# A change to a kernel

A Trainium2 kernel in Tile. Each change is traced through the code before it is run; then its result is given, and at the end why.

## The inputs

From the reference program:

~~~python
D_MODEL = 1024
BATCH = 1
SEQ = 512
DEPTH = 1
GDN_HEADS = 8
GDN_DK = 128
GDN_DV = 128
GDN_CONV = 4
GDN_CHUNK = 64
FOX_HEADS = 8
FOX_DH = 128
FOX_BLOCK = 128
D_FF = 4 * D_MODEL
EPS = 1e-6
GDN_QK_W = GDN_HEADS * GDN_DK
GDN_V_W = GDN_HEADS * GDN_DV
FOX_W = FOX_HEADS * FOX_DH
IN_SPLITS = (GDN_QK_W, GDN_QK_W, GDN_V_W, GDN_V_W, GDN_HEADS, GDN_HEADS,
             FOX_W, FOX_W, FOX_W, FOX_HEADS, D_MODEL, D_MODEL)
N_IN = sum(IN_SPLITS)
kernel_name = "hybrid_gdn_fox_gated_merge_block"
_drawn_inputs = setup_inputs
def setup_inputs(seed: int = 0) -> dict:
    key = jax.random.key(seed)
    ks = jax.random.split(key, 20)
    f32 = jnp.float32
    def nrm(k, shape, fan_in):
        return jax.random.normal(k, shape, f32) * (fan_in ** -0.5)
    def gain(k, shape):
        return 1.0 + 0.02 * jax.random.normal(k, shape, f32)
    dt = jnp.exp(jax.random.uniform(ks[5], (DEPTH, GDN_HEADS), f32,
                                    minval=float(np.log(1e-3)), maxval=float(np.log(1e-1))))
    return {
        "x": jax.random.normal(ks[0], (BATCH, SEQ, D_MODEL), f32),
        "norm_mix_g": gain(ks[1], (DEPTH, D_MODEL)),
        "w_in": nrm(ks[2], (DEPTH, D_MODEL, N_IN), D_MODEL),
        "gdn_conv_w": nrm(ks[3], (DEPTH, GDN_CONV, 2 * GDN_QK_W + GDN_V_W), GDN_CONV),
        "gdn_a_log": jnp.log(jax.random.uniform(ks[4], (DEPTH, GDN_HEADS), f32, minval=1.0, maxval=16.0)),
        "gdn_dt_bias": dt + jnp.log(-jnp.expm1(-dt)),
        "gdn_norm_g": gain(ks[6], (DEPTH, GDN_DV)),
        "fox_q_norm_g": gain(ks[7], (DEPTH, FOX_DH)),
        "fox_k_norm_g": gain(ks[8], (DEPTH, FOX_DH)),
        "fox_f_bias": jax.random.uniform(ks[9], (DEPTH, FOX_HEADS), f32, minval=2.0, maxval=6.0),
        "w_proj_gdn": nrm(ks[10], (DEPTH, GDN_V_W, D_MODEL), GDN_V_W),
        "w_proj_fox": nrm(ks[11], (DEPTH, FOX_W, D_MODEL), FOX_W),
        "w_out": nrm(ks[12], (DEPTH, D_MODEL, D_MODEL), D_MODEL),
        "norm_mlp_g": gain(ks[13], (DEPTH, D_MODEL)),
        "w_up": nrm(ks[14], (DEPTH, D_MODEL, D_FF), D_MODEL),
        "w_down": nrm(ks[15], (DEPTH, D_FF, D_MODEL), D_FF),
    }
def setup_inputs(seed=0):
    import zlib
    import numpy as np
    out = dict(_drawn_inputs(seed))
    spreads = {}
    factors = {'norm_mix_g': 4.378,
     'gdn_norm_g': 8.0,
     'fox_q_norm_g': 8.0,
     'fox_k_norm_g': 8.0,
     'norm_mlp_g': 12.158}
    for name, (base, spread) in spreads.items():
        noise = np.random.default_rng([zlib.crc32(name.encode()), seed]).standard_normal(out[name].shape)
        drawn = base * np.exp(spread * noise) if base else spread * noise
        out[name] = __import__('jax').numpy.asarray(drawn.astype(out[name].dtype))
    for name, factor in factors.items():
        out[name] = (out[name] * factor).astype(out[name].dtype)
    return out
~~~

## The kernel

This version passes the check below. Parts that the changes do not touch are left out, as marked.

~~~python
from contextlib import ExitStack
import concourse.bass as bass
import concourse.tile as tile
from concourse import mybir
from concourse.masks import (make_causal_mask, make_identity,
                             make_lower_triangular, make_upper_triangular)
F32 = mybir.dt.float32
F32R = mybir.dt.float32r
AF = mybir.ActivationFunctionType
ALU = mybir.AluOpType
AX = mybir.AxisListType
PSUM = bass.MemoryType.PSUM
DRAM = bass.MemoryType.DRAM
P = 128
T = 512
D = 1024
KT = D // P
H = 8
NCH = T // P
EPS = 1e-6
NPG = 53
NACC = 12
NB21 = 2
LA_MLP = 3
LA_RAW_MLP = 5
PER_UNIT = 2
PIN = (400, 400, 0)
NMM = 3
NZX = 5
DC = 2
NWARM = 10
NZ1 = 5
LA_NEW = 7
LA_RAW = 3
LA_SPLIT = 2
INV_STEP = 2500
def hybrid_block(tc, a, out):
    nc = tc.nc
    ctx = ExitStack()
    cp = ctx.enter_context(tc.tile_pool(name="cp", bufs=1))
    pgp = ctx.enter_context(tc.tile_pool(name="pgp", bufs=NPG))
    wraw = ctx.enter_context(tc.tile_pool(name="wraw", bufs=3))
    whl = ctx.enter_context(tc.tile_pool(name="whl", bufs=4))
    smp = ctx.enter_context(tc.tile_pool(name="smp", bufs=8))
    drp = ctx.enter_context(tc.tile_pool(name="drp", bufs=1, space=DRAM))
    mix = ExitStack()
    cm = mix.enter_context(tc.tile_pool(name="cm", bufs=1))
    rwp = mix.enter_context(tc.tile_pool(name="rwp", bufs=3))
    fxp = mix.enter_context(tc.tile_pool(name="fxp", bufs=2))
    fox = ExitStack()
    psx = ExitStack()
    pmm = psx.enter_context(tc.tile_pool(name="pmm", bufs=NMM, space=PSUM))
    pat = psx.enter_context(tc.tile_pool(name="pat", bufs=8 - NMM, space=PSUM))
    n_names = [0]
    def nm(s):
        n_names[0] += 1
        return f"{s}_{n_names[0]}"
    TAGS = {"junk": 2, "proj": 4}
    TAGS_OF = {"relu": "proj", "z": "proj", "sg": "proj", "sq": "junk"}
    FOX_TAGS = ("bias", "p", "pTs")
    def page(dt=F32, s="pg"):
        if s in FOX_TAGS:
            return fxp.tile([P, T], dt, tag=s, name=nm(s))
        tag = TAGS_OF.get(s, s)
        if tag in TAGS:
            return pgp.tile([P, T], dt, tag=tag, name=nm(s), bufs=TAGS[tag])
        return pgp.tile([P, T], dt, tag="pg", name=nm(s))
    KEEP = ("ones", "expo", "ident", "c_norm_mlp_g", "rs_h", "ss_h")
    def const(shape, s, dt=F32):
        return (cp if s in KEEP else cm).tile(shape, dt, tag=s, name=s)
    def small(n, s="sm"):
        return smp.tile([P, n], F32, tag="sm", name=nm(s))
    def mmps(s="mm"):
        return pmm.tile([P, T], F32, tag="mm", name=nm(s))
    def atps(s="at"):
        return pat.tile([P, T], F32, tag="at", name=nm(s))
    def v3(ap, n):
        return ap.rearrange("p (a b) -> p a b", a=n)
    def bc(ap, n):
        return ap.unsqueeze(2).to_broadcast(list(ap.shape) + [n])
    def cs(c):
        return slice(c * P, (c + 1) * P)
    mm = nc.tensor.matmul
    vec, act, pool = nc.vector, nc.scalar, nc.gpsimd
    def transposes(src, s):
        pt = atps(s)
        for c in range(NCH):
            nc.tensor.transpose(pt[:, cs(c)], src[:, cs(c)], ident)
        return pt
    tasks = []
    def tick():
        for t in list(tasks):
            try:
                next(t)
            except StopIteration:
                tasks.remove(t)
    def finish(*which):
        while any(t in tasks for t in which):
            tick()
    def start(gen):
        tasks.append(gen)
        return gen
    seq = [("w_ab", 0)] + [("w_z", i) for i in range(NZ1)]
    NC, NSUB = 4, 2
    NF = 3
    FOX = [("w_f", 0, p, s_) for s_ in range(NSUB) for p in ("P1", "P2")]
    for c in range(NF):
        FOX += [(w, c_, p, s_) for w, c_, p in (
            ("w_f", c, "P5"), ("w_f", c + 1, "P2"), ("w_z", NZ1, ""), ("w_f", c, "P3"), ("w_f", c, "P6"),
            ("w_f", c + 1, "P1"), ("w_z", NZ1 + 1, ""), ("w_f", c, "P7"), ("w_z", NZ1 + 2, ""), ("w_f", c, "P4"))
            for s_ in range(NSUB) if (w == "w_f" and c_ < NF) or (w == "w_z" and c == NF - 1 and s_ == 0)]
    ORDER = ("P1", "P2", "P5", "P3", "P6", "P7", "P4")
    MLP = [("w_o", 0, p, s_) for p, s_ in (("P1", 0), ("P2", 0), ("P1", 1), ("P2", 1))]
    MLP += [(w, 0, p, s_) for w, ps in (("w_o", ORDER[2:]), ("w_u", ORDER[:2])) for p in ps for s_ in range(NSUB)]
    for c in range(NC):
        more = c + 1 < NC
        MLP += [(w, c_, p, s_) for w, c_, p in (
            ("w_u", c, "P5"), ("w_d", c - 1 if more else -1, "P4"), ("w_u", c, "P3"), ("w_u", c, "P6"), ("w_u", c, "P7"),
            ("w_u", c, "P4"), ("w_d", c, "P1"), ("w_d", -1 if more else c - 1, "P4"), ("w_d", c, "P2"), ("w_d", c, "P5"),
            ("w_u", c + 1, "P1"), ("w_d", c, "P3" if more else "P6"), ("w_d", c, "P6" if more else "P3"),
            ("w_u", c + 1, "P2"), ("w_d", c, "P7")) for s_ in range(NSUB) if 0 <= c_ < NC]
    MLP += [("w_d", NC - 1, "P4", s_) for s_ in range(NSUB)]
    FACTOR = {"P1": (0, None), "P2": (3, None), "P5": (1, "P1"), "P6": (2, "P5"), "P3": (2, None), "P7": (1, "P3"),
              "P4": (3, "P6")}
    seq += [(p, (w, c, s_)) if p else (w, c) for w, c, p, s_ in FOX]
    for g, nme in enumerate(("w_ga", "w_gb")):
        seq += [("w_gdn", g * 12 + i) for i in range(12)] + [(nme, i) for i in range(KT)]
    seq += [("w_pf", i) for i in range(KT)] + [("w_pg", i) for i in range(KT)]
    seq += [(p, (w, c, s_)) for w, c, p, s_ in MLP]
# ... lines 130 to 132 left out
    fresh = [wraw, fox.enter_context(tc.tile_pool(name="fraw", bufs=3)),
             fox.enter_context(tc.tile_pool(name="fraw2", bufs=NB21))]
    def load(n):
        nme, i = seq[n]
        if nme in FACTOR:
            w, c, s_ = i
            q, old = FACTOR[nme]
            if old is None:
                raw = fresh[2 if nme == "P2" else s_].tile([P, D], F32, tag="raw", name=nm("draw"))
                nc.sync.dma_start(raw, a[w][c, q, s_])
            else:
                raw = factors[old, i]
                assert seq.index((old, i)) < len(units)
                nc.gpsimd.dma_start(raw, a[w][c, q, s_], accum_op=ALU.add)
            factors[nme, i] = raw
            raws[n] = raw, [slice(0, D)]
            return
        w = 256 if nme == "w_ab" else D
        raw = wraw.tile([P, D], F32, tag="raw", name=nm("raw"))
        cuts = [slice(0, 512), slice(512, D)] if 0 < n < 3 else [slice(0, w)]
        for c in cuts:
            nc.sync.dma_start(raw[:, c], a[nme][i][:, c])
        raws[n] = raw, cuts
    def prefetch_raw(n):
        for m in range(pos[0], min(len(seq), n)):
            if m not in raws:
                load(m)
    def prefetch_new(n):
        for m in range(pos[0], min(len(seq), n)):
            if m not in raws and seq[m][0] in FACTOR and FACTOR[seq[m][0]][1] is None and fresh:
                load(m)
    def prefetch_split(n):
        while len(units) < min(len(seq), n):
            raw, cuts = raws[len(units)]
            hi = whl.tile([P, D], F32R, tag="hi", name=nm("hi"))
            if not units:
                h3 = v3(hi[:, 0:512], KT)
                r3 = v3(raw[:, 0:256], KT)
                act.copy(h3[:, :, 0:32], r3)
                vec.tensor_tensor(h3[:, :, 32:64], r3, h3[:, :, 0:32].bitcast(F32), op=ALU.subtract)
                units.append((hi, None))
                continue
            lo = whl.tile([P, D], F32R, tag="lo", name=nm("lo"))
            for c in cuts:
                act.copy(hi[:, c], raw[:, c])
                vec.tensor_tensor(lo[:, c], raw[:, c], hi[:, c].bitcast(F32), op=ALU.subtract)
            units.append((hi, lo))
    def unit(nme):
        n = pos[0]
        assert seq[n][0] == nme, (seq[n], nme)
        pos[0] += 1
        prefetch_raw(n + 1 + LA_RAW)
        prefetch_new(n + 1 + LA_NEW)
        prefetch_split(n + 1 + LA_SPLIT)
        return units[n]
    def dense(nme, rhi, rlo, cols=P, more=False):
        hi, lo = unit(nme)
        ps = mmps()
        o = ps[:cols, :]
        for k in range(KT):
            if more and k == KT // 2:
                tick()
            w = hi[:, k * cols:(k + 1) * cols]
            mm(o, w, rhi(k), start=(k == 0), stop=False)
            mm(o, w, rlo(k), start=False, stop=False)
        tick()
        for k in range(KT):
            mm(o, lo[:, k * cols:(k + 1) * cols], rhi(k), start=False, stop=(k == KT - 1))
        return ps
    def split(src, scale=None, dst=None):
        hi, lo = dst or (page(F32R, "hi")[:, :], page(F32R, "lo")[:, :])
        if scale is None:
            act.copy(hi, src)
            vec.tensor_tensor(lo, src, hi.bitcast(F32), op=ALU.subtract)
        else:
            act.activation(hi, src, AF.Copy, scale=scale)
            vec.scalar_tensor_tensor(lo, src, scale, hi.bitcast(F32),
                                     op0=ALU.mult, op1=ALU.subtract)
        return hi, lo
    ones = const([P, P], "ones")
    vec.memset(ones, 1.0)
    warm = const([P, 1], "warm")
    act.copy(warm, ones[:, 0:1])
    expo = const([P, 16], "expo")
    vec.memset(expo, -0.5)
# ... lines 218 to 222 left out
    def small_in(name, shape, eng=None):
        t = const(shape, "c_" + name)
        (eng or nc.sync).dma_start(t, a[name])
        return t
    def small_row(name, n):
        t = const([P, n], "c_" + name)
        nc.sync.dma_start(t, a[name].partition_broadcast(P))
        return t
    mix_g = small_in("norm_mix_g", [P, KT], nc.gpsimd)
    xt = [page(s="x") for _ in range(KT)]
    for k in range(KT):
        nc.sync.dma_start(xt[k], a["xT"][k])
        if k < 2:
            prefetch_raw(2 + k)
# ... lines 237 to 240 left out
    convw = small_in("conv", [P, 24, 4])
    gdn_g = small_in("gdn_norm_g", [P, 1])
    fq_g = small_in("fox_q_norm_g", [P, 1])
    fk_g = small_in("fox_k_norm_g", [P, 1])
# ... lines 245 to 254 left out
    for b in range(4):
        act.copy(blk_id[b * 32:(b + 1) * 32, :], ident[b * 32:(b + 1) * 32, b * 32:(b + 1) * 32])
    fqs = const([P, 1], "fqs")
    pool.tensor_scalar(fqs, fq_g, float(P) ** -0.5, None, op0=ALU.mult)
    def rsq(dst, src):
        pool.tensor_tensor(dst, src, expo[:, 0:src.shape[-1]], op=ALU.pow)
    def sumsq(sqs):
        pss = atps("ss")
        for c in range(NCH):
            mm(pss[:, c * 64:(c + 1) * 64], sqs[:, cs(c)], ones[:, 0:64], start=True, stop=True)
        return pss
    def inv_rms(pss, rs, rb):
        for c in range(NCH):
            vec.tensor_scalar(rs[:, c:c + 1], pss[:, c * 64:c * 64 + 1], 1.0 / D, EPS, op0=ALU.mult, op1=ALU.add)
        rsq(rs, rs)
        yield
        prb = atps("rb")
        for c in range(NCH):
            mm(prb[:, cs(c)], rs[:, c:c + 1].to_broadcast([P, P]), ident, start=True, stop=True)
        act.copy(rb, prb)
    uhi, ulo = [page(F32R, "uhi") for _ in range(KT)], [page(F32R, "ulo") for _ in range(KT)]
    rs = const([P, NCH], "rs")
    rb = const([P, T], "rb")
    def xh(k):
        return xs[k][0]
    def xl(k):
        return xs[k][1]
    def uh(k):
        return uhi[k][:, :]
    def ul(k):
        return ulo[k][:, :]
    xs = []
    spots = [page(F32R, tag)[:, :] for _ in range(2) for tag in FOX_TAGS]
    sqs = page(s="proj")
    for k in range(KT):
        xs.append(split(xt[k], mix_g[:, k:k + 1], dst=spots[2 * k:2 * k + 2] if k < 3 else None))
        if k < 2:
            prefetch_split(2 + k)
        sq = page(s="sq") if k else sqs
        act.activation(sq, xt[k], AF.Square)
        if k:
            vec.tensor_tensor(sqs, sqs, sq, op=ALU.add)
    first = [unit("w_ab"), unit("w_z"), unit("w_z")]
    fps = [mmps() for _ in first]
# ... lines 299 to 302 left out
        for (hi, lo), o in zip(first[1:], fps[1:]):
# ... lines 304 to 306 left out
    pss = sumsq(sqs)
    def normalise():
        for k in range(KT):
            vec.scalar_tensor_tensor(xt[k], xt[k], mix_g[:, k:k + 1], rb, op0=ALU.mult, op1=ALU.mult)
            split(xt[k], dst=(uh(k), ul(k)))
            if k % 2:
                yield
    beta = const([P, NCH, H], "beta")
    gf = const([P, NCH, 16], "gf")
    ghi = const([P, NCH, 8], "ghi", F32R)
    glo = const([P, NCH, 8], "glo")
    kds = const([P, NCH, H], "kds")
    dec = const([P, NCH, H], "dec")
    nbe = const([P, NCH, H], "nbe")
    cc = const([P, NCH, H], "cc")
    rowd = drp.tile([3, NCH, H, P], F32, tag="rowd", name="rowd")
    def rowc(t):
        return t[:, :].unsqueeze(1).to_broadcast([P, NCH, H])
    def gates(ps):
        abT = page(s="abT")
        act.copy(abT[:64, :], ps[:64, :])
        yield from inv_rms(pss, rs, rb)
        start(normalise())
        yield
        pt = atps("abt")
        for c in range(NCH):
            mm(pt[:, c * 32:(c + 1) * 32], abT[:64, cs(c)], blk_id[0:64, :], start=True, stop=True)
        ab = const([P, NCH, 32], "ab")
        vec.tensor_tensor(ab, v3(pt[:, 0:NCH * 32], NCH), bc(rs[:, :], 32), op=ALU.mult)
        act.activation(beta, ab[:, :, 8:16], AF.Exp, scale=-1.0)
        aexp = const([P, H], "aexp")
        act.activation(aexp, alog, AF.Exp)
        yy = const([P, NCH, 16], "yy")
        vec.tensor_tensor(yy[:, :, 0:8], ab[:, :, 0:8], rowc(dtb), op=ALU.add)
        vec.tensor_tensor(yy[:, :, 8:16], ab[:, :, 16:24], rowc(fbias), op=ALU.add)
        vec.tensor_scalar(yy[:, :, 8:16], yy[:, :, 8:16], -1.0, None, op0=ALU.mult)
        ee = const([P, NCH, 16], "ee")
        vec.scalar_tensor_tensor(ee, yy, -1.0, yy, op0=ALU.mult, op1=ALU.min)
        act.activation(ee, ee, AF.Exp)
        yield
        vec.tensor_scalar(beta, beta, 1.0, None, op0=ALU.add)
        vec.reciprocal(beta, beta)
        zz = const([P, NCH, 16], "zz")
        vec.tensor_scalar(zz, ee, 2.0, None, op0=ALU.add)
        vec.reciprocal(zz, zz)
        vec.tensor_tensor(zz, zz, ee, op=ALU.mult)
        vec.tensor_tensor(ee, zz, zz, op=ALU.mult)
# ... lines 354 to 357 left out
        vec.scalar_tensor_tensor(pp, pp, 1.0, zz, op0=ALU.add, op1=ALU.mult)
        vec.tensor_scalar(yy, yy, 0.0, None, op0=ALU.max)
        vec.scalar_tensor_tensor(gf, pp, 2.0, yy, op0=ALU.mult, op1=ALU.add)
        vec.scalar_tensor_tensor(gf[:, :, 0:8], gf[:, :, 0:8], -1.0, rowc(aexp), op0=ALU.mult, op1=ALU.mult)
        vec.tensor_scalar(gf[:, :, 8:16], gf[:, :, 8:16], -1.0, None, op0=ALU.mult)
        act.copy(ghi, gf[:, :, 0:8])
        vec.tensor_tensor(glo, gf[:, :, 0:8], ghi[:, :, :].bitcast(F32), op=ALU.subtract)
        yield
# ... lines 366 to 382 left out
        yield
        pt = atps("rowsT")
        nc.tensor.transpose(pt[:96, 0:P], rows[:, :, :, :].rearrange("p k c h -> p (k c h)"), ident)
        rowsT = const([96, P], "rowsT")
        vec.tensor_copy(rowsT, pt[:96, 0:P])
        nc.sync.dma_start(rowd[:, :, :, :].rearrange("k c h t -> (k c h) t"), rowsT)
        vec.tensor_tensor(kds, tot[:, :, 0:8], cum[:, :, 0:8], op=ALU.subtract)
        act.activation(kds, kds, AF.Exp)
        act.activation(dec, tot[:, :, 0:8], AF.Exp)
        vec.scalar_tensor_tensor(nbe, beta, -1.0, rows[:, 0], op0=ALU.mult, op1=ALU.mult)
    def row_tile(src, v=None):
        t = rwp.tile([P, T], F32, tag="row", name=nm("row"))
        nc.sync.dma_start(v3(t[:, :], NCH) if v else t, src)
        return t
    def row_page(kind, h):
        return row_tile(rowd[kind, :, h, :].partition_broadcast(P), True)
    G = 4
    NI = G * NCH
    B = 32
    ssqa = const([P, NCH, H], "ssqa")
    omd = drp.tile([H, P, T], F32, tag="omd", name="omd")
    obd = drp.tile([H, P, T], F32, tag="obd", name="obd")
    def uppers(shape=(P, NCH, P)):
        return upper[:, :].unsqueeze(1).to_broadcast(list(shape))
    spent = []
    def decays(g, box, after=None):
        while after is not None and after in tasks:
            yield
        hs = range(g * G, g * G + G)
        brs = {}
        for p in range(0, G, DC):
            while any(h not in spent for h in hs[:p]):
                yield
            pds = {}
            for h in hs[p:p + DC]:
                pds[h] = atps("D")
                for j, gg in enumerate((ghi[:, :, :].bitcast(F32), glo)):
                    gu = page(F32R, "gu")
                    pool.tensor_tensor(v3(gu[:, :], NCH), uppers(), bc(gg[:, :, h], P), op=ALU.mult)
                    mm(pds[h], slow, gu, start=(j == 0), stop=(j == 1))
                yield
            for h in hs[p:p + DC]:
                em = emp.tile([P, T], F32, tag="em", name=nm("em"))
                act.activation(em, pds[h], AF.Exp)
                box[h] = [em]
            yield
            for h in hs[p:p + DC]:
                em = box[h][0]
                pool.tensor_tensor(v3(em[:, :], NCH), v3(em[:, :], NCH), uppers(), op=ALU.mult)
                br = row_page(1, h)
                yield
                eb = emp.tile([P, T], F32, tag="em", name=nm("eb"))
                pool.tensor_tensor(eb, em, br, op=ALU.mult)
                box[h].append(eb)
                yield
    def project(h, j):
        ps = dense("w_gdn", uh, ul)
        cw = convw[:, h * 3 + j, :]
        y = page(s="conv")
        act.activation(y, ps, AF.Copy, scale=cw[:, 3:4])
        for i in (2, 1, 0):
            s = 3 - i
            vec.scalar_tensor_tensor(y[:, s:], ps[:, :T - s], cw[:, i:i + 1], y[:, s:],
                                     op0=ALU.mult, op1=ALU.add)
        act.activation(y, y, AF.Silu)
        return y
    def head(h, AT, q, k, v, box, res):
        pk = transposes(k, "ktm")
        junk = page(s="junk")
        act.activation(junk, pk, AF.Square)
        sk = small(8, "ssk")
        vec.tensor_reduce(sk[:, 0:4], v3(junk[:, :], NCH), axis=AX.X, op=ALU.add)
        vec.tensor_scalar(sk[:, 0:4], sk[:, 0:4], EPS, None, op0=ALU.add)
        rsq(sk[:, 4:8], sk[:, 0:4])
        kn = page(s="kn")
        vec.tensor_tensor(v3(kn[:, :], NCH), v3(pk[:, :], NCH), bc(sk[:, 4:8], P), op=ALU.mult)
        yield
        pq = transposes(q, "qtm")
        junk = page(s="junk")
        act.activation(junk, pq, AF.Square)
        vec.tensor_reduce(ssqa[:, :, h], v3(junk[:, :], NCH), axis=AX.X, op=ALU.add)
        yield
        pv = transposes(v, "vtm")
        vb = page(s="vb")
        vec.tensor_tensor(v3(vb[:, :], NCH), v3(pv[:, :], NCH), bc(beta[:, :, h], P), op=ALU.mult)
        pk2 = transposes(kn, "kT")
        kT = page(s="kT")
        act.copy(kT, pk2)
        yield
        while len(box.get(h, ())) < 2:
            yield
        em, eb = box[h]
        pkk = atps("kk")
        for c in range(NCH):
            mm(pkk[:, cs(c)], kT[:, cs(c)], kT[:, cs(c)], start=True, stop=True)
        hi_ = h % G
        vec.tensor_tensor(AT[:, hi_ * NCH:(hi_ + 1) * NCH, :].rearrange("p a b -> p (a b)"), pkk, eb, op=ALU.mult)
        er = row_page(0, h)
        pool.tensor_tensor(v3(kn[:, :], NCH), v3(kn[:, :], NCH), bc(kds[:, :, h], P), op=ALU.mult)
        yield
        pkq = atps("kq")
        for c in range(NCH):
            mm(pkq[:, cs(c)], kT[:, cs(c)], q[:, cs(c)], start=True, stop=True)
        am = page(s="am")
        vec.tensor_tensor(am, pkq, em, op=ALU.mult)
        pool.tensor_tensor(q, q, er, op=ALU.mult)
        res[hi_] = (kT, q, kn, vb, am)
        spent.append(h)
    HB = B // 2
    x_id = const([P, B * HB], "x_id")
    def invert(AT):
# ... lines 494 to 498 left out
        E_ = sbp.tile([P, B * B], F32, tag="sub", name=nm("E"))
        vec.transpose(E_[:, :].rearrange("p (c d i) -> p c d i", c=B, d=2),
                      dg[:, :].rearrange("p (i c) -> p c i", i=NI).unsqueeze(2).to_broadcast([P, B, 2, NI]))
        X_ = page(s="X")
# ... lines 503 to 507 left out
        for j in range(B - 1):
            r, n = B - 1 - j, j // 2 + 1
            tmp = smp.tile([P, 144], F32, tag="tmp", name=nm("tmp"), bufs=2)
# ... lines 511 to 521 left out
        XT = page(s="XT")
# ... lines 523 to 525 left out
        X2 = sbp.tile([P, NI, 64], F32, tag="sub", name=nm("X2"))
        pool.memset(X2[0:32, :, 32:64], 0.0)
        act.copy(X2[0:32, :, 0:32], Xd3[0:32, :, :])
        act.copy(X2[32:64, :, 32:64], Xd3[32:64, :, :])
        yield
        qs = page(s="Q")
        for p in range(2):
            b0, b1 = bl[2 * p], bl[2 * p + 1]
            pq = atps("Qp")
            for i in range(NI):
                mm(pq[b1, i * B:(i + 1) * B], AT[b0, i, b1], Xd3[b0, i, :], start=True, stop=True)
            (vec.tensor_copy if p else act.copy)(qs[b1, :], pq[b1, :])
        for b in range(4):
            act.copy(AT[bl[b], :, bl[b]], XT3[bl[b], :, :])
        yield
        for p in range(2):
# ... lines 542 to 567 left out
    def scan(g, AT, hd):
        st = None
        for c in range(NCH):
            s = cs(c)
            if c > 0:
                pw = atps("w")
                for i in range(G):
                    mm(pw[:, cs(i)], hd[i][0][:, s], st[:, cs(i)], start=True, stop=True)
                for i in range(G):
                    r = hd[i][3][:, s]
                    vec.scalar_tensor_tensor(r, pw[:, cs(i)], nbe[:, c, g * G + i:g * G + i + 1], r,
                                             op0=ALU.mult, op1=ALU.add)
                yield
            pv = atps("v")
            for i in range(G):
                mm(pv[:, cs(i)], AT[:, i * NCH + c, :], hd[i][3][:, s], start=True, stop=True)
            vn = page(s="vn")
            act.copy(vn, pv)
            yield
            if c < NCH - 1:
                pS = atps("S")
                for i in range(G):
                    mm(pS[:, cs(i)], hd[i][2][:, s], vn[:, cs(i)], start=True, stop=True)
                sn = page(s="st")
                if c == 0:
                    vec.tensor_copy(sn, pS)
                else:
                    for i in range(G):
                        vec.scalar_tensor_tensor(sn[:, cs(i)], st[:, cs(i)], dec[:, c, g * G + i:g * G + i + 1],
                                                 pS[:, cs(i)], op0=ALU.mult, op1=ALU.add)
            po = atps("o")
            for i in range(G):
                if c > 0:
                    mm(po[:, cs(i)], hd[i][1][:, s], st[:, cs(i)], start=True, stop=False)
                mm(po[:, cs(i)], hd[i][4][:, s], vn[:, cs(i)], start=(c == 0), stop=True)
            om = page(s="om")
            act.copy(om, po)
            junk = page(s="junk")
            act.activation(junk, om, AF.Square)
            if c < NCH - 1:
                st = sn
            yield
            so = small(12, "sso")
            vec.tensor_reduce(so[:, 0:4], v3(junk[:, :], G), axis=AX.X, op=ALU.add)
            vec.tensor_scalar(so[:, 4:8], ssqa[:, c, g * G:(g + 1) * G], EPS, EPS * P * P, op0=ALU.add, op1=ALU.mult)
            vec.tensor_tensor(so[:, 0:4], so[:, 0:4], so[:, 4:8], op=ALU.add)
            vec.tensor_scalar(so[:, 0:4], so[:, 0:4], 1.0 / P, None, op0=ALU.mult)
            rsq(so[:, 8:12], so[:, 0:4])
            pool.tensor_tensor(v3(om[:, :], G), v3(om[:, :], G), bc(so[:, 8:12], P), op=ALU.mult)
            nc.sync.dma_start(omd[g * G:(g + 1) * G, :, s].rearrange("h p e -> p h e"), v3(om[:, :], G))
    def group_chain(g, AT, hd, heads):
        while any(t in tasks for t in heads):
            yield
        yield from invert(AT)
        yield from scan(g, AT, hd)
    def gdn_group(g, box):
        AT = atp.tile([P, NI, P], F32, tag="AT", name=nm("AT"))
        hd = [None] * G
        hts = []
        for i in range(G):
            h = g * G + i
            ys = []
            for j in range(3):
                ys.append(project(h, j))
                tick()
            hts.append(start(head(h, AT, *ys, box, hd)))
        return start(group_chain(g, AT, hd, hts))
    fox_qk, fox_v = {}, {}
    foxd = drp.tile([3, NCH, P, T], F32, tag="foxd", name="foxd")
    def load_heads(h):
        for kept, n, of in ((fox_qk, h // 2, {2: 1, 3: 2}), (fox_v, h // G, {1: 0})):
            if n in of and n not in kept:
                kept[n] = [page(s="fqk") for _ in range(NCH)]
                for tb in range(NCH):
                    nc.sync.dma_start(kept[n][tb], foxd[of[n], tb])
    def fox_worker():
        done = 0
        while done < H:
            h = done
            done += 1
            hh = h % 2
            if not hh:
                if h >= G:
                    load_heads(h)
                    yield
                    yield
                qk, vt = fox_qk[h // 2], fox_v[h // G]
                sq = small(32, "fss")
                for tb in range(NCH):
                    junk = page(s="junk")
                    act.activation(junk, qk[tb], AF.Square)
                    vec.tensor_reduce(sq[:, 4 * tb:4 * tb + 4], v3(junk[:, :], 4), axis=AX.X, op=ALU.add)
                vec.tensor_scalar(sq[:, 0:16], sq[:, 0:16], 1.0 / P, EPS, op0=ALU.mult, op1=ALU.add)
                rsq(sq[:, 16:32], sq[:, 0:16])
                for tb in range(NCH):
                    t = v3(qk[tb][:, :], 4)
                    pool.tensor_tensor(t, t, bc(sq[:, 16 + 4 * tb:20 + 4 * tb], P), op=ALU.mult)
            nr = row_page(2, h)
            yield
# ... lines 667 to 679 left out
            for step in range(NCH + 2):
                i = step
                if i < NCH:
# ... lines 683 to 691 left out
                    sm = small(4, "fsm")
                    pt = page(s="p")
                    vec.tensor_tensor_reduce(out=pt[:, :n], in0=psc[:, :n], in1=bias[:, :n], scale=1.0,
                                             scalar=-3.0e38, op0=ALU.add, op1=ALU.max, accum_out=sm[:, 0:1])
                    vec.tensor_scalar(sm[:, 1:2], sm[:, 0:1], -1.0, None, op0=ALU.mult)
                    act.activation(pt[:, :n], pt[:, :n], AF.Exp, bias=sm[:, 1:2], accum_out=sm[:, 2:3])
                    st[i] = [pt, sm]
                i = step - 1
                if 0 <= i < NCH:
                    n = (i + 1) * P
                    pt, sm = st[i]
                    vec.reciprocal(sm[:, 3:4], sm[:, 2:3])
                    vec.tensor_scalar(pt[:, :n], pt[:, :n], sm[:, 3:4], None, op0=ALU.mult)
                    pT = atps("pT")
                    for c in range(i + 1):
                        nc.tensor.transpose(pT[:, cs(c)], pt[:, cs(c)], ident)
                    pTs = page(s="pTs")
                    act.copy(pTs[:, :n], pT[:, :n])
                    st[i] = pTs
                i = step - 2
                if 0 <= i < NCH:
                    if po is None:
                        po = atps("fo")
                    for c in range(i + 1):
                        mm(po[:, cs(i)], vt[c][:, cs(h % G)], st[i][:, cs(c)], start=(c == 0), stop=(c == i))
                yield
            o = page(s="ob")
            act.copy(o, po)
            nc.sync.dma_start(obd[h], o)
    gt = start(gates(fps[0]))
    tick()
    tick()
    zd = drp.tile([H, P, T], F32, tag="zd", name="zd")
    def zstore(h, ps):
        z = page(s="proj")
        if h < NZX:
            vec.tensor_tensor(z, ps, rb, op=ALU.mult)
            ps = z
        act.activation(z, ps, AF.Silu)
        nc.sync.dma_start(zd[h], z)
    def zgate(h):
        if h < 2:
            ps = fps[1 + h]
        elif h < NZX:
            ps = dense("w_z", xh, xl)
        else:
            ps = dense("w_z", uh, ul)
        zstore(h, ps)
        tick()
    for h in range(NZ1):
        zgate(h)
    finish(*tasks)
    def of_half(pg_, f):
        return pg_[:, f * 256:(f + 1) * 256]
    class Pinned:
        def __init__(self, eng, pinned):
            self.eng, self.pinned = eng, pinned
        def __getattr__(self, op):
            f = getattr(self.eng, op)
            return (lambda *args, **kw: tc.keep_in_program_order(f(*args, **kw))) if self.pinned[0] else f
    pins = [False], [False], [False]
    pvec, pact, ppe = [Pinned(eng, pin) for eng, pin in zip((vec, act, nc.tensor), pins)]
    later = []
    SUMS = (("P5", "a"), ("P5", "b"), ("P6", "a"), ("P3", "a"), ("P3", "b"), ("P6", "b"), ("P7", "a"), ("P7", "b"),
            ("P4", "a"), ("P4", "b"))
    def of_pages(pages):
        return lambda part, f, t: pages[part][:, f * 256 + t * P:f * 256 + (t + 1) * P]
    def tokens_product(p, s_, form, ps, first):
        whi, wlo = units[pos[0] - 1]
        for t in range(2):
            for f in range(2):
                wh, wl = whi[:, f * T:(f + 1) * T], wlo[:, f * T:(f + 1) * T]
                shi, slo = form(0, f, t), form(1, f, t)
                last = s_ == NSUB - 1 and f == 1
                ppe.matmul(ps[t], shi, wh, start=first and s_ == 0 and f == 0, stop=False, skip_group_check=True)
                ppe.matmul(ps[t], slo, wh, start=False, stop=False, skip_group_check=True)
                ppe.matmul(ps[t], shi, wl, start=False, stop=last, skip_group_check=True)
    def add_task(acc, ps, op):
        pvec.tensor_tensor(acc, acc, ps, op=op)
    def cost(task):
        f, *args = task
        if f is count:
            return 0
        return 0 if f is form_task and args[2] in ("P1", "P2", "P4") and args[4] == "a" else 1
    def next_task():
        f, *args = later.pop(0)
        f(*args)
    def new_units(n, la):
        new = range(len(units), min(len(seq), n + 1 + la))
        for m in new:
            hi, lo = whl.tile([P, D], F32R, tag="hi", name=nm("hi")), whl.tile([P, D], F32R, tag="lo", name=nm("lo"))
            pact.copy(hi, raws[m][0])
            units.append((hi, lo))
        return new
    def new_lows(new):
        for m in new:
            hi, lo = units[m]
            pvec.tensor_tensor(lo, raws[m][0], hi[:, :].bitcast(F32), op=ALU.subtract)
    psx.close()
    pfx = psx.enter_context(tc.tile_pool(name="pfx", bufs=2, space=PSUM))
    def fxps(tag):
        return pfx.tile([P, T], F32, tag=tag, name=nm("fx"))
    fx_x, fx_forms = {}, {}
    def fox_form(p, s_, step):
        def q(i, j):
            return [xt[4 * s_ + 2 * j + f][:, i * 256:(i + 1) * 256] for f in range(2)]
        def x_of(p):
            return [of_half(fx_x[p, s_], f) for f in range(2)]
        if step == "a":
            x = fx_x[p, s_] = page(s="fs")
            a_, op, b_ = {"P5": lambda: (q(1, 0), ALU.subtract, q(1, 1)), "P6": lambda: (x_of("P5"), ALU.subtract, q(0, 0)),
                          "P3": lambda: (q(0, 1), ALU.add, x_of("P6")), "P7": lambda: (q(0, 0), ALU.subtract, q(1, 0))}[p]()
            for f in range(2):
                pvec.tensor_tensor(of_half(x, f), a_[f], b_[f], op=op)
            hi = page(F32R, "fsh")
            pact.copy(hi, x)
            fx_forms[p, s_] = [hi]
        else:
            hi, = fx_forms[p, s_]
            lo = page(F32R, "fsl")
            pvec.tensor_tensor(lo, fx_x[p, s_], hi[:, :].bitcast(F32), op=ALU.subtract)
            fx_forms[p, s_].append(lo)
    def fox_factor(p, s_):
        at = {"P1": (0, 0), "P2": (0, 1), "P4": (1, 1)}.get(p)
        if not at:
            while len(fx_forms.get((p, s_), ())) < 2:
                next_task()
            return of_pages(fx_forms[p, s_])
        i, j = at
        return lambda part, f, t: (uhi, ulo)[part][4 * s_ + 2 * j + f][:, cs(2 * i + t)]
# ... lines 822 to 826 left out
    FX_TAG = {"P1": "U{}", "P2": "V", "P5": "W", "P3": "W", "P6": "U{}", "P7": "U{}", "P4": "U{}"}
    FX_TO = {"P1": (0, 0, ALU.add), "P2": (0, 0, ALU.add), "P5": (1, 1, ALU.add), "P3": (0, 1, ALU.add),
             "P6": (0, 1, ALU.subtract), "P7": (1, 1, ALU.subtract), "P4": (1, 0, ALU.add)}
    def fox_evict(c, p, t, ps):
        i, l, op = FX_TO[p]
        acc = fx_out.setdefault((c, i, l), {})
        if t not in acc:
            acc[t] = page(s="fqk")
            pact.copy(acc[t], ps)
            return
        pvec.tensor_tensor(acc[t], acc[t], ps, op=op)
    def fox_done(c, i, l):
        for t in range(2):
            tb = 2 * i + t
            acc = fx_out[c, i, l][t]
            if (c, l) == (0, 0) or (c, l) == (0, 1):
                fox_qk.setdefault(l, [None] * NCH)[tb] = acc
            elif (c, l) == (1, 0):
                fox_v.setdefault(0, [None] * NCH)[tb] = acc
            else:
                nc.sync.dma_start(foxd[0 if c == 1 else 1 + l, tb], acc)
    pins[2][0] = True
    evicted = []
    adds = {}
    for k, (w, c, p, s_) in enumerate(FOX):
# ... lines 852 to 854 left out
        used = 0
        for f, *args in evicted:
            f(*args)
            used += f is fox_evict
        evicted = []
        new_lows(new)
        prefetch_raw(n + 1 + LA_RAW_MLP)
        prefetch_new(n + 1 + LA_NEW)
        if w == "w_z":
            ps = fxps("V")
            hi, lo = units[n]
            for k in range(KT):
                ppe.matmul(ps, hi[:, cs(k)], uh(k), start=(k == 0), stop=False)
                ppe.matmul(ps, hi[:, cs(k)], ul(k), start=False, stop=False)
            for k in range(KT):
                ppe.matmul(ps, lo[:, cs(k)], uh(k), start=False, stop=(k == KT - 1))
            evicted = [(zstore, c, ps)]
            continue
        form = fox_factor(p, s_)
        while later and used < PER_UNIT:
            used += 1
            next_task()
        tag = FX_TAG[p].format(c % 2)
        first = p in ("P1", "P2", "P5")
        if first and s_ == 0:
            fx_bank[c, tag] = [fxps(tag), fxps(tag)]
        ps = fx_bank[c, tag]
        tokens_product(p, s_, form, ps, first)
        if s_ == NSUB - 1:
            i, l, op = FX_TO[p]
            evicted = [(fox_evict, c, p, t, ps[t]) for t in range(2)]
            adds[c, i, l] = adds.get((c, i, l), 0) + 1
            if adds[c, i, l] == (1 if (i, l) == (1, 0) else 2):
                evicted.append((fox_done, c, i, l))
    for f, *args in evicted:
        f(*args)
    assert not later
    pins[2][0] = False
    psx.close()
    fox.close()
    del fresh[:]
    pmm = psx.enter_context(tc.tile_pool(name="pmm2", bufs=NMM, space=PSUM))
    pat = psx.enter_context(tc.tile_pool(name="pat2", bufs=8 - NMM, space=PSUM))
    atp = mix.enter_context(tc.tile_pool(name="atp", bufs=1))
    sbp = mix.enter_context(tc.tile_pool(name="sbp", bufs=1))
    emp = mix.enter_context(tc.tile_pool(name="emp", bufs=4))
    box = {}
    start(decays(0, box))
    fw = start(fox_worker())
    ch0 = gdn_group(0, box)
    start(decays(1, box, ch0))
    gad = drp.tile([KT, P, T], F32, tag="gad", name="gad")
    for h in range(H):
        ps = dense("w_ga", uh, ul, more=True)
        sg = page(s="proj")
        act.copy(sg, ps)
        nc.sync.dma_start(gad[h], sg)
        tick()
    finish(ch0)
    ch1 = gdn_group(1, box)
    def lst(ts_, j):
        return lambda k: ts_[k][j]
    oa, sga, sgb = [], [], []
    def gate_gdn():
        zs = []
        for h in range(H):
            z = page(s="z")
            nc.sync.dma_start(z, zd[h])
            zs.append(z)
            if h % 4 == 3:
                yield
        for h in range(H):
            while h >= G and ch1 in tasks:
                yield
            om = row_tile(omd[h])
            yield
            pt = transposes(om, "omT")
            vec.scalar_tensor_tensor(zs[h], pt, gdn_g, zs[h], op0=ALU.mult, op1=ALU.mult)
            oa.append(split(zs[h]))
            yield
    gg = start(gate_gdn())
    for n in range(KT):
        ps = dense("w_gb", uh, ul)
        sg = page(s="sgb")
        act.copy(sg, ps)
        sgb.append(sg)
        tick()
    finish(fw)
    for n in range(KT):
        act.activation(sgb[n], sgb[n], AF.Sigmoid)
    obs = [split(row_tile(obd[h])) for h in range(H)]
    for n in range(KT):
        ps = dense("w_pf", lst(obs, 0), lst(obs, 1))
        vec.tensor_tensor(sgb[n], ps, sgb[n], op=ALU.mult)
        if n >= KT // 2:
            for h in (2 * n - KT, 2 * n - KT + 1):
                sga.append(page(s="sga"))
                nc.sync.dma_start(sga[h], gad[h])
        tick()
    finish(gg)
    for n in range(KT):
        act.activation(sga[n], sga[n], AF.Sigmoid)
    mix.close()
    fresh[:] = [wraw, ctx.enter_context(tc.tile_pool(name="draw", bufs=3)),
                ctx.enter_context(tc.tile_pool(name="draw2", bufs=NB21))]
    accp = ctx.enter_context(tc.tile_pool(name="accp", bufs=NACC))
    def accpage(s):
        return accp.tile([P, T], F32, tag="acc", name=nm(s))
    def quarters(s):
        return [{(i, j): page(s=s) for j in range(2) for i in range(2)} for _ in range(NSUB)]
    def form_task(q, res, p, s_, steps):
        if "a" in steps:
            x = {"P1": (0, 0), "P2": (0, 1), "P4": (1, 1)}.get(p)
            if x is not None:
                x = q[x]
            elif p == "P7":
# ... lines 971 to 980 left out
            hi = page(F32R, "shi")
            pact.copy(hi, x)
            res[p, s_, "x"], res[p, s_, "hi"] = x, hi
        if "b" in steps:
# ... lines 985 to 988 left out
    def forms_later(qs, res, steps, parts=range(NSUB), front=False):
        new = [(form_task, qs[s_], res, p, s_, st) for p, st in steps for s_ in parts]
        later[:] = new + later if front else later + new
    merged = quarters("m")
    mforms = {}
    for n in range(KT):
        s_, j, f = n // 4, n // 2 % 2, n % 2
        ps = dense("w_pg", lst(oa, 0), lst(oa, 1))
        sg = sga[n]
        vec.tensor_tensor(sg, ps, sg, op=ALU.mult)
        for i in range(2):
            pool.tensor_tensor(of_half(merged[s_][i, j], f), of_half(sg, i), of_half(sgb[n], i), op=ALU.add)
        if n == 3:
            forms_later(merged, mforms, (("P1", "a"), ("P1", "b"), ("P2", "a"), ("P2", "b")) + SUMS[:6], (0,))
# ... lines 1003 to 1007 left out
    pat = ctx.enter_context(tc.tile_pool(name="pall", bufs=8, space=PSUM))
    BANKS = {"P1": ("U", True), "P2": ("W", True), "P5": ("V", True), "P6": ("U", False), "P3": ("V", False),
             "P7": ("U", False), "P4": ("U", False)}
    accs = [[accpage("acc") for _ in range(2)] for _ in range(NCH)]
    for tb in range(NCH):
        for l in range(2):
            nc.sync.dma_start(accs[tb][l], a["x"][tb][:, l * T:(l + 1) * T])
    banks_of, left = {}, {}
    def apart(w, c):
        return w == "w_o" or (w, c) == ("w_d", NC - 1)
    def banks(w, c, p, s_):
        b, first = ("X", True) if apart(w, c) and p == "P4" else BANKS[p]
        if first and s_ == 0:
            banks_of[w, c, b] = [atps("mlp"), atps("mlp")]
        return banks_of[w, c, b], first
    def count(w, c, i, l, done):
        n = left[w, c, i, l] = left.get((w, c, i, l), 0) + 1
        if n == (1 if not apart(w, c) and (i, l) == (1, 0) else 2):
            done(i, l)
    def add_product(w, c, p, ps, done):
        add, sub = ALU.add, ALU.subtract
        for i, l, op in {"P1": [(0, 0, add)], "P2": [(0, 0, add)], "P5": [(1, 1, add)], "P3": [(0, 1, add)],
                         "P6": [(0, 1, sub)], "P7": [(1, 1, sub)] + ([(1, 0, add)] if apart(w, c) else []),
                         "P4": [(1, 0, add)]}[p]:
            for t in range(2):
                yield add_task, accs[2 * i + t][l], ps[t], op
            yield count, w, c, i, l, done
    hq = quarters("hq")
    hforms = {}
    rs_h = const([P, NCH], "rs_h")
    ss_h = const([P, NCH, 2], "ss_h")
    before = []
    ready = [2, 2]
    def h_done(i, l):
        for t in range(2):
            junk = page(s="junk")
            pact.activation(junk, accs[2 * i + t][l], AF.Square, accum_out=ss_h[:, 2 * i + t, l:l + 1])
        ready[i] -= 1
        if not ready[i]:
            later[:0] = [(rms_h, i), (scale_h, i, 0), (scale_h, i, 1)]
    def rms_h(i):
        sl = slice(2 * i, 2 * i + 2)
        pvec.tensor_tensor(rs_h[:, sl], ss_h[:, sl, 0], ss_h[:, sl, 1], op=ALU.add)
        pvec.tensor_scalar(rs_h[:, sl], rs_h[:, sl], 1.0 / D, EPS, op0=ALU.mult, op1=ALU.add)
        rsq(rs_h[:, sl], rs_h[:, sl])
    def scale_h(i, l):
        hn = []
        for t in range(2):
            x = page(s="proj")
            pvec.tensor_scalar(x, accs[2 * i + t][l], rs_h[:, 2 * i + t:2 * i + t + 1], None, op0=ALU.mult)
            hn.append(x)
        before.append((turn_h, i, l, hn))
    def turn_h(i, l, hn):
        for j in range(2):
            pt = atps("hnT")
            for f in range(2):
                for t in range(2):
                    ppe.transpose(pt[:, f * 256 + t * P:f * 256 + (t + 1) * P], hn[t][:, cs(2 * j + f)], ident)
            for f in range(2):
                n = 4 * l + 2 * j + f
                pact.activation(of_half(hq[l][i, j], f), of_half(pt, f), AF.Copy, scale=mlp_g[:, n:n + 1])
        if l:
            forms_later(hq, hforms, SUMS if i else (("P1", "a"), ("P1", "b"), ("P2", "a"), ("P2", "b")), front=True)
# ... lines 1071 to 1086 left out
    def blocks_product(c, p, s_, forms, ps, first):
        whi, wlo = units[pos[0] - 1]
        for j in range(2):
            for f in range(2):
                o = of_half(ps[s_], f)
                for part, wx in ((0, whi), (1, whi), (0, wlo)):
                    for kb in (2 * j, 2 * j + 1):
                        ppe.matmul(o, wx[:, (2 * kb + f) * P:(2 * kb + f + 1) * P], of_half(forms[j][part], kb % 2),
                                   start=first and f == 0 and part == 0 and wx is whi and kb == 0,
                                   stop=wx is wlo and kb == 3, skip_group_check=True)
    def give(i, l):
        for tb in (2 * i, 2 * i + 1):
            nc.sync.dma_start(out[tb][:, l * T:(l + 1) * T], accs[tb][l])
    MADE = {"P2": (("P1", "a"), ("P1", "b")), "P6": (("P2", "a"), ("P2", "b")), "P4": SUMS}
# ... lines 1101 to 1122 left out
        ps, first = banks(w, c, p, s_)
# ... lines 1124 to 1146 left out
    def units(w):
        n = w.shape[1] // P
        return c(w.reshape(KT, P, n, P).transpose(2, 1, 0, 3).reshape(n, P, D))
# ... lines 1150 to 1166 left out
    def tokens_quarters(w):
        n = w.shape[0] // D
        wq = w.reshape(n, 2, 2, 2, P, 2, T)
        return c(np.stack([wq[:, :, j, :, :, l] for j, l in quarters], 1).transpose(0, 1, 2, 4, 3, 5)
                 .reshape(n, 4, 2, P, D))
# ... lines 1172 to 1188 left out
def kernel(**inputs):
# ... lines 1190 to 1195 left out
    aps = {n: nc.dram_tensor(n, v.shape, mybir.dt.from_np(v.dtype), kind="ExternalInput").ap()
           for n, v in arrays.items()}
    out = nc.dram_tensor("out", (NCH, P, D), F32, kind="ExternalOutput").ap()
# ... lines 1199 to 1203 left out
~~~

## The check

Each version is built for the chip and then run in the instruction-level simulator with its race detector on. The run must end, and the outputs must be finite and agree with the reference within bounds. A version can fail by a data race, a semaphore race, a deadlock, NaN or inf, wrong values, a read of memory that it has not written, or a refusal by the build. The simulator fills memory that was never written with NaN and refuses most reads of bytes that still belong to an earlier tile. Tile gives a tile its slot at its first write; tiles of one tag take their slots in the order in which the code first writes them, while other ready work may be reordered; a deadlock over slots is found when the kernel is built.

## Change 1, to the kernel above

~~~diff
--- before.py
+++ after.py
@@ -56,7 +56,7 @@
         n_names[0] += 1
         return f"{s}_{n_names[0]}"
     TAGS = {"junk": 2, "proj": 4}
-    TAGS_OF = {"relu": "proj", "z": "proj", "sg": "proj", "sq": "junk"}
+    TAGS_OF = {"relu": "proj", "z": "proj", "sq": "junk"}
     FOX_TAGS = ("bias", "p", "pTs")
     def page(dt=F32, s="pg"):
         if s in FOX_TAGS:
@@ -73,6 +73,8 @@
     def mmps(s="mm"):
         return pmm.tile([P, T], F32, tag="mm", name=nm(s))
     def atps(s="at"):
+        if pat is None:
+            return fxps("U1")
         return pat.tile([P, T], F32, tag="at", name=nm(s))
     def v3(ap, n):
         return ap.rearrange("p (a b) -> p a b", a=n)
@@ -322,11 +324,12 @@
     rowd = drp.tile([3, NCH, H, P], F32, tag="rowd", name="rowd")
     def rowc(t):
         return t[:, :].unsqueeze(1).to_broadcast([P, NCH, H])
+    norm = []
     def gates(ps):
         abT = page(s="abT")
         act.copy(abT[:64, :], ps[:64, :])
         yield from inv_rms(pss, rs, rb)
-        start(normalise())
+        norm.append(start(normalise()))
         yield
         pt = atps("abt")
         for c in range(NCH):
@@ -620,18 +623,20 @@
             yield
         yield from invert(AT)
         yield from scan(g, AT, hd)
-    def gdn_group(g, box):
+    def gdn_group(g, box, heads=(0, 0, 0, 0)):
         AT = atp.tile([P, NI, P], F32, tag="AT", name=nm("AT"))
         hd = [None] * G
         hts = []
         for i in range(G):
             h = g * G + i
+            limit[0] = max(limit[0], heads[i])
             ys = []
             for j in range(3):
                 ys.append(project(h, j))
                 tick()
             hts.append(start(head(h, AT, *ys, box, hd)))
         return start(group_chain(g, AT, hd, hts))
+    limit = [0]
     fox_qk, fox_v = {}, {}
     foxd = drp.tile([3, NCH, P, T], F32, tag="foxd", name="foxd")
     def load_heads(h):
@@ -643,6 +648,9 @@
     def fox_worker():
         done = 0
         while done < H:
+            if done >= limit[0]:
+                yield
+                continue
             h = done
             done += 1
             hh = h % 2
@@ -740,7 +748,7 @@
         tick()
     for h in range(NZ1):
         zgate(h)
-    finish(*tasks)
+    finish(*norm)
     def of_half(pg_, f):
         return pg_[:, f * 256:(f + 1) * 256]
     class Pinned:
@@ -788,6 +796,7 @@
             hi, lo = units[m]
             pvec.tensor_tensor(lo, raws[m][0], hi[:, :].bitcast(F32), op=ALU.subtract)
     psx.close()
+    pat = None
     pfx = psx.enter_context(tc.tile_pool(name="pfx", bufs=2, space=PSUM))
     def fxps(tag):
         return pfx.tile([P, T], F32, tag=tag, name=nm("fx"))
@@ -870,6 +879,9 @@
                 ppe.matmul(ps, lo[:, cs(k)], uh(k), start=False, stop=(k == KT - 1))
             evicted = [(zstore, c, ps)]
             continue
+        if gt in tasks:
+            assert c == 0 and k < 8
+            tick()
         form = fox_factor(p, s_)
         while later and used < PER_UNIT:
             used += 1
@@ -902,16 +914,22 @@
     start(decays(0, box))
     fw = start(fox_worker())
     ch0 = gdn_group(0, box)
+    limit[0] = G
     start(decays(1, box, ch0))
-    gad = drp.tile([KT, P, T], F32, tag="gad", name="gad")
-    for h in range(H):
-        ps = dense("w_ga", uh, ul, more=True)
-        sg = page(s="proj")
-        act.copy(sg, ps)
-        nc.sync.dma_start(gad[h], sg)
-        tick()
+    gad = drp.tile([2, KT, P, T], F32, tag="gad", name="gad")
+    def gate(nme, g):
+        for n in range(KT):
+            ps = dense(nme, uh, ul, more=True)
+            sg = page(s="proj")
+            act.copy(sg, ps)
+            nc.sync.dma_start(gad[g, n], sg)
+            tick()
+    def gate_back(g, n, to):
+        to.append(page(s="sg"))
+        nc.sync.dma_start(to[n], gad[g, n])
+    gate("w_ga", 0)
     finish(ch0)
-    ch1 = gdn_group(1, box)
+    ch1 = gdn_group(1, box, (0, 0, H, H))
     def lst(ts_, j):
         return lambda k: ts_[k][j]
     oa, sga, sgb = [], [], []
@@ -933,12 +951,9 @@
             oa.append(split(zs[h]))
             yield
     gg = start(gate_gdn())
+    gate("w_gb", 1)
     for n in range(KT):
-        ps = dense("w_gb", uh, ul)
-        sg = page(s="sgb")
-        act.copy(sg, ps)
-        sgb.append(sg)
-        tick()
+        gate_back(1, n, sgb)
     finish(fw)
     for n in range(KT):
         act.activation(sgb[n], sgb[n], AF.Sigmoid)
@@ -948,8 +963,7 @@
         vec.tensor_tensor(sgb[n], ps, sgb[n], op=ALU.mult)
         if n >= KT // 2:
             for h in (2 * n - KT, 2 * n - KT + 1):
-                sga.append(page(s="sga"))
-                nc.sync.dma_start(sga[h], gad[h])
+                gate_back(0, h, sga)
         tick()
     finish(gg)
     for n in range(KT):
~~~

### Trace

1. The hunks in order.
- `TAGS_OF` loses `"sg"`, so `page(s="sg")` now draws from tag "pg" (53 slots), not "proj" (4 slots).
- `atps` returns `fxps("U1")` when `pat is None`.
- `gates` records `normalise` in `norm`.
- `gdn_group` gains `heads` and raises `limit[0]`; `fox_worker` yields while `done >= limit[0]`.
- `finish(*tasks)` becomes `finish(*norm)`; `pat = None` follows `psx.close()`.
- The FOX loop ticks while `gt in tasks`, under an assert.
- `gad` becomes `[2, KT, P, T]`; `gate` stores both gates through "proj" pages; `gate_back` reloads into "pg" pages.
- The second group is called with `(0, 0, H, H)`; `sgb` now goes through DRAM.

2. Do `uhi`/`ulo` exist before FOX reads them? `normalise` starts in the second tick of `gates`, inside the two explicit `tick()` calls, so `norm` is not empty. It yields at k=1,3,5,7 and ends on its fifth tick. `zgate` gives 1+1+2+2+2 = 8 ticks. `finish(*norm)` closes any remainder.

3. Can the new assert fire? FOX entries 0..3 are c=0 P1/P2, 4..5 are c=0 P5, and 6..7 are `("w_f", 1, "P2")` with c=1. The real limit is therefore k<6, not 8. `gates` gets 10 ticks before FOX and up to 6 more. The printed lines show five yields: one in `inv_rms`, then after `normalise`, `ee`, `glo`, and before `rowsT`. Part of `gates` is left out; the assert would need eleven more yields in 17 lines. Nothing printed shows that.

4. Bank use if `gates` does run on: `pfx` has tags U0, U1, V, W with two buffers each, 8 banks. U1 is first used by FOX at c=1 P1, after k=6. The printed `pt` tiles of `gates` are read before its next yield, so none is printed as crossing `psx.close()`. `fps[0]` and `pss` are read in the first tick. `fxps` is bound before any call with `pat` None, and `pat` is rebound to "pat2" later.

5. Can `fox_worker` wait for ever? `limit[0]` is 0 during group 0, G=4 after it, and H=8 at i=2 of group 1. `finish(ch0)` does not depend on `fw`. `finish(fw)` comes after limit 8, so generation ends.

6. DRAM shapes: `gad[g, n]` is [P, T], and g is 0 or 1. `gate("w_ga", 0)` pairs with `gate_back(0, h, sga)`, and `gate("w_gb", 1)` with `gate_back(1, n, sgb)`. `to[n]` is the page just appended, since `sga` gets h = 0..7 in order. ACT copies PSUM to SBUF and DMA carries SBUF to DRAM; both are legal routes.

7. Which pages share "proj" now? `"z"` still maps to it. `gate_gdn` allocates eight z pages on four slots: z0..z3 in its first tick, z4..z7 in its second. `gg` starts just before `gate("w_gb", 1)`. In the first trip `dense(..., more=True)` ticks at k=4 (z0..z3 written) and again before the low products (z4..z7 written). Only afterwards does `sg = page(s="proj")` receive `act.copy(sg, ps)`.

8. First writes in "proj" therefore run z0..z3, z4..z7, sg0..sg7. z4..z7 take the slots of z0..z3 as these are released by their splits. sg0 then needs one of z4..z7 to be released. Before the change the "w_gb" results went straight into "pg" pages, so that dependence is new.

9. Is that wait by itself a cycle? With sg0 stuck, the "mm" tag (NMM=3) fills with n=0,1,2, and n=3's matmuls wait. Releasing z4 needs `ch1`, then `transposes(om)` in an "at" bank, then `split(zs[4])`, which takes two "pg" pages. None of these uses "mm". So far it is a stall, not a deadlock.

10. The "pg" order must be followed as well. After `gate("w_gb", 1)`, `gate_back(1, n, sgb)` first-writes eight "pg" pages by DMA from `gad[1, n]`. `sgb[0]` waits on the store of sg0, hence on a release among z4..z7. If `split(zs[4])`, or any "pg" page of `ch1`, is written in code after `sgb[0]`, it must wait for that DMA. The chain then closes: sgb[0] → gad[1,0] → sg0 → z4 → `split(zs[4])` → sgb[0].

11. So when is `split(zs[4])` issued? Group 1 has 12 projections with two ticks each, 24 ticks. Heads 4 and 5 are spent at ticks 11 and 17. `decays` resumes at 18 and has head 7's second factor at tick 24. Head 7 starts after tick 24 and needs five ticks, so `group_chain` enters `invert` in tick 5 of the "w_gb" loop. That loop has 8×3 = 24 ticks.

12. `scan` yields 2 times at c=0 and 3 at each of c=1..3: 11 yields. With Y yields in `invert`, `ch1` ends in loop tick 16+Y. `gg` stands after it in `tasks`; it issues `row_tile(omd[4])` in that tick and `split(zs[4])` in tick 17+Y. To land by tick 24, Y must be at most 7.

13. `invert` is partly left out. Two yields are printed around the Q stage. The 31-trip elimination loop, the XT step and the 26 lines of block merges are not printed. Y above 7 looks plausible, though the printed lines do not prove it.

14. Is page pressure an independent danger? Near loop tick 10, "pg" holds in code order `uhi`/`ulo` 16, `hd` 20, `oa` 8, fox `qk` 4 and `vt` 4, which is 52. The inversion's X, XT and Q come on top, against NPG=53. Fox heads 4..7 are now deferred into this window; by the printed yields they end about loop tick 21. An excess is not a cycle by itself, but it leaves little slack and points the same way.

15. Races: Tile places every semaphore and orders tiles and DRAM tiles, `gad` included, so nothing printed suggests one. Values are unchanged, since an fp32 copy goes through DRAM.

16. Weighing: the generators end, and the shapes and operands close. The serious fault is the shared "proj" tag: the "w_gb" results queue behind z4..z7, while `sgb`'s "pg" pages may queue ahead of the work that frees z4..z7. It depends on Y, which is not wholly visible. The forecast is a slot deadlock found at build, with passing as the alternative if `invert` yields seven times or fewer.

Verdict before the run: it deadlocks (chance of passing: 36 in 100).

### Result

The version deadlocked.

~~~text
DeadlockException: Deadlock detected!
Tile bias_1009_4895 (needed by I-4896, InstActivation from kernel.py::695) is waiting for a slot of tag 'bias' of pool 'fxp' (bufs=2); all of that tag's slots are held by bias_989_4779, bias_997_4853.
Tile hi_1006_4882 (needed by I-4884, InstTensorCopy from kernel.py::179) is waiting for a slot of tag 'hi' of pool 'whl' (bufs=4); all of that tag's slots are held by hi_876_4325, hi_914_4462, hi_949_4591, hi_979_4703.
Tile mm_951_4595 (needed by I-4596, InstMatmult from kernel.py::198) is waiting for a slot of tag 'mm' of pool 'pmm2' (bufs=3); all of that tag's slots are held by mm_846_4219, mm_878_4329, mm_916_4466.
Tile raw_1047_5086 (needed by I-5087, InstDMACopy from kernel.py::156) is waiting for a slot of tag 'raw' of pool 'wraw' (bufs=3); all of that tag's slots are held by raw_1005_4880, raw_1031_5003, raw_978_4701.
Tile proj_865_4295 (needed by I-4296, InstTensorCopy from kernel.py::924) is waiting for a slot of tag 'proj' of pool 'pgp' (bufs=4); all of that tag's slots are held by z_861_4279, z_862_4281, z_863_4283, z_864_4285.
Tile Xd_975_4693 (needed by I-4694, InstStreamTranspose from kernel.py::523) is waiting for a slot of tag 'pg' of pool 'pgp' (bufs=53); all of that tag's slots are held by X_909_4448, am_726_3706, am_773_3920, am_838_4189, am_898_4405, conv_656_3383, conv_706_3601, conv_744_3783, conv_799_4020, fqk_736_3754, fqk_737_3755, fqk_738_3756, fqk_739_3757, fqk_938_4564, fqk_939_4565, fqk_940_4566, fqk_941_4567, hi_888_4369, hi_911_4456, hi_934_4546, hi_959_4628, kT_717_3653, kT_760_3853, kT_825_4115, kT_873_4319, kn_705_3591, kn_743_3773, kn_798_4010, kn_850_4239, lo_889_4370, lo_912_4457, lo_935_454 [cut]
If the tiles on a line above must be live at the same time, raise bufs= for their tag or give some of them another tag.
  line 1213, in kernel: with tile.TileContext(nc, schedule_with_timeline_sim=True) as tc:
~~~

## Trying a fix

Steps 7 to 9 saw `proj_865` (sg0) queue behind `z_861` to `z_864` (z4..z7), but called it a stall. The closing edge is `Xd_975`, a "pg" page of `invert`, not step 10's `sgb[0]`. The 53 slots recount as `uhi`/`ulo` 16, `hd` 20, `oa` of heads 0..3 8, `fqk` 8 and `X_909`; the list is cut, so part of this is inferred. `uhi`/`ulo` go free after the last "w_gb" matmul. `mm_951` waits for the eviction into `proj_865`, and z4..z7 wait for `ch1`, hence for `Xd_975`. Fox heads 6 and 7 likely queue behind it. The new `sg = page(s="proj")` set this off. The w_gb results must precede z4..z7 in "proj"; starting `gg` after the gate does so without space.

~~~diff
--- before.py
+++ after.py
@@ -951,6 +951,6 @@
             oa.append(split(zs[h]))
             yield
+    gate("w_gb", 1)
     gg = start(gate_gdn())
-    gate("w_gb", 1)
     for n in range(KT):
         gate_back(1, n, sgb)
~~~

Every w_gb result now leaves through "proj" before any z page, so `uhi`/`ulo` go free without `ch1`. The eight `oa` pages of heads 0..3 also leave this window: at `Xd` the count is about 45 of 53. The risk moves to `obs`: `hd` 20, `sgb` 8 and `obs` 16 make 44, plus a few scan and `oa` pages. The w_pf products need no new "pg" page, so they release `obs`. The unprinted lines leave some doubt. Chance of passing: 84 in 100.

The patched version passed the check.

The patched version passed, so the run bears out that putting the w_gb results before z4..z7 in "proj" removes the deadlock; it does not show that no other remedy would do, and it was not run on a chip. The patch cures the fault. It gives up the ticks in which heads 0..3 of `gate_gdn` ran beside that gate; holding back only its loads for `h >= G` until `ch1` has ended might be another place. The 45 pages rested on the cut list, and fox heads 6 and 7 on left-out lines; both stay unproven.

## Why change 1 failed

The rule, from the check's text: tiles of one tag take slots in the code's first-write order, so a result on a shared tag gets a slot only after every tile written ahead of it has taken one and a slot is free, even where the tiles that hold the slots wait for another task. Before the change the w_gb results were "pg" pages through `page(s="sgb")`: they did not queue behind the z pages, and evacuating PSUM did not need `ch1` to have ended.

On a chip. The build stops while the instructions are being ordered, so no program exists and nothing reaches a chip.

The trace in hindsight. Step 9 is false at "So far it is a stall, not a deadlock". Step 16 is false at "It depends on Y": the chain through `Xd_975` closes whichever tick `split(zs[4])` lands in.

Step 10's chain through `sgb[0]` is not what stopped the build: the head of "pg" is earlier in code. Step 14 counted 52 correctly, and `X_909` makes 53, but its "not a cycle by itself" was never joined to step 8.

Steps 12 and 13 rested on left-out lines, yet the message bounds Y. `Xd_975` follows `hi_959` (tick 10), so `invert`, entered in tick 5, has at least six yields before it and two printed after: Y is at least 8. The patched version also removes the link from sg0 to z4 in step 10's chain.

Step 3 undercounts the left-out lines of `gates`: lines 354 to 357 belong to it as well, so there are 21, not 17. This does not bear on the failure.

To carry over. When results are moved onto a tag that another task fills ahead of its own wait, list which pages the stalled producer keeps live, and check whether the task that would free the tag needs one of those slots.
